# Two-layer pooling and latent-attention trunk with gated per-layer embeddings

A Trainium2 kernel in Tile, and a series of changes to it. Each change is traced through the code, then its result is given.

The kernel keeps activations transposed, 128 channels by 256 tokens, and streams 406 weight chunks on `nc.sync` into 4 `raw` buffers, each cut into high and low halves in 8 `hl` buffers. TensorE accumulates high and low products in single-bank `ps` tiles; ScalarE and VectorE split operands, evacuate banks and apply norms, gates and softmax. `rstd_steps` turns sums of squares into a reciprocal root per token and broadcasts it over partitions. Layer 0 runs the pooling mixer and layer 1 latent attention over 16 heads, and `mixer_end` closes each layer with the residual, the gate and the projection. Tile inserts the waits from the tiles each instruction reads and writes, while `InOrder` pins TensorE, and at times ScalarE and VectorE, to program order.

## The reference

~~~python
import jax, jax.numpy as jnp
from jax import lax
import numpy as np
D_MODEL = 2048
BATCH = 1
SEQ = 256
DEPTH = 2
PLE_DIM = 256
POOL_EXPAND = 2
E_POOL = POOL_EXPAND * D_MODEL
POOL_WINDOWS = (2, 4, 8, 16)
N_POOL_GROUPS = len(POOL_WINDOWS)
G_POOL = E_POOL // N_POOL_GROUPS
N_HEADS = D_MODEL // 128
Q_RANK = 512
KV_RANK = 512
NOPE_DIM = 128
ROPE_DIM = 64
V_DIM = 128
QK_DIM = NOPE_DIM + ROPE_DIM
E_MLA = N_HEADS * V_DIM
ROPE_THETA = 10000.0
Q_BLOCK = 128
SM_SCALE = QK_DIM ** -0.5
NEG_INF = -1e30
EPS = 1e-6
N_POOL_LAYERS = (DEPTH + 1) // 2
N_MLA_LAYERS = DEPTH // 2
MLA_IN_DIM = Q_RANK + KV_RANK + ROPE_DIM + E_MLA
kernel_name = "hybrid_pool_mla_sandwich_ple"
def rms_norm(x, g):
    xf = x.astype(jnp.float32)
    y = xf * lax.rsqrt(jnp.mean(xf * xf, axis=-1, keepdims=True) + EPS)
    return (y * g.astype(jnp.float32)).astype(x.dtype)
def rope(x, cos, sin):
    x1, x2 = jnp.split(x.astype(jnp.float32), 2, axis=-1)
    out = jnp.concatenate([x1 * cos - x2 * sin, x2 * cos + x1 * sin], axis=-1)
    return out.astype(x.dtype)
def pool_mixer(xn, w_in, w_group, scale, w_out):
    B, S, _ = xn.shape
    z = xn @ w_in
    u, g = jnp.split(z, 2, axis=-1)
    uf = u.astype(jnp.float32)
    csum = jnp.concatenate([jnp.zeros((B, 1, E_POOL), jnp.float32), jnp.cumsum(uf, axis=1)], axis=1)
    t = jnp.arange(S)
    pooled = []
    for j, w in enumerate(POOL_WINDOWS):
        sl = slice(j * G_POOL, (j + 1) * G_POOL)
        c = csum[:, :, sl]
        lagged = jnp.concatenate([jnp.zeros((B, w - 1, G_POOL), jnp.float32), c[:, :S - w + 1]], axis=1)
        count = jnp.minimum(t + 1, w).astype(jnp.float32)[None, :, None]
        pooled.append((c[:, 1:] - lagged) / count - uf[:, :, sl])
    pooled = jnp.stack(pooled, axis=2).astype(xn.dtype)
    mixed = jnp.einsum('bsgc,gcd->bsgd', pooled, w_group).reshape(B, S, E_POOL)
    return (mixed * scale * jax.nn.silu(g)) @ w_out
def causal_block_attention(q, k, v):
    B, S, H, Dq = q.shape
    nb = S // Q_BLOCK
    qb = q.reshape(B, nb, Q_BLOCK, H, Dq).transpose(1, 0, 2, 3, 4)
    kpos = jnp.arange(S)
    def one_block(args):
        qi, blk = args
        qpos = blk * Q_BLOCK + jnp.arange(Q_BLOCK)
        s = jnp.einsum('bqhd,bkhd->bhqk', qi, k, preferred_element_type=jnp.float32) * SM_SCALE
        s = jnp.where(kpos[None, :] <= qpos[:, None], s, NEG_INF)
        pr = jax.nn.softmax(s, axis=-1).astype(v.dtype)
        return jnp.einsum('bhqk,bkhd->bqhd', pr, v)
    out = lax.map(one_block, (qb, jnp.arange(nb)))
    return out.transpose(1, 0, 2, 3, 4).reshape(B, S, H, V_DIM)
def mla_mixer(xn, cos, sin, w_in, q_norm, w_uq, kv_norm, w_ukv, w_out):
    B, S, _ = xn.shape
    z = xn @ w_in
    q_lat = z[..., :Q_RANK]
    kv_lat = z[..., Q_RANK:Q_RANK + KV_RANK]
    k_pe = z[..., Q_RANK + KV_RANK:Q_RANK + KV_RANK + ROPE_DIM]
    g = z[..., Q_RANK + KV_RANK + ROPE_DIM:]
    q = (rms_norm(q_lat, q_norm) @ w_uq).reshape(B, S, N_HEADS, QK_DIM)
    kv = (rms_norm(kv_lat, kv_norm) @ w_ukv).reshape(B, S, N_HEADS, NOPE_DIM + V_DIM)
    q_nope, q_pe = q[..., :NOPE_DIM], q[..., NOPE_DIM:]
    k_nope, v = kv[..., :NOPE_DIM], kv[..., NOPE_DIM:]
    q_pe = rope(q_pe, cos[:, :, None, :], sin[:, :, None, :])
    k_pe = rope(k_pe, cos, sin)
    q = jnp.concatenate([q_nope, q_pe], axis=-1)
    k = jnp.concatenate([k_nope, jnp.broadcast_to(k_pe[:, :, None, :], (B, S, N_HEADS, ROPE_DIM))], axis=-1)
    o = causal_block_attention(q, k, v).reshape(B, S, E_MLA)
    return (o * jax.nn.silu(g)) @ w_out
def setup_inputs(seed: int = 0) -> dict:
    key = jax.random.key(seed)
    ks = jax.random.split(key, 24)
    f32 = jnp.float32
    def nrm(k, shape, fan_in):
        return jax.random.normal(k, shape, f32) * (fan_in ** -0.5)
    def gain(k, shape):
        return 1.0 + 0.02 * jax.random.normal(k, shape, f32)
    offs = jax.random.randint(ks[2], (BATCH, 1), 0, 1024, dtype=jnp.int32)
    positions = offs + jnp.arange(SEQ, dtype=jnp.int32)[None, :]
    return {
        "x": jax.random.normal(ks[0], (BATCH, SEQ, D_MODEL), f32),
        "p": jax.random.normal(ks[1], (DEPTH, BATCH, SEQ, PLE_DIM), f32),
        "positions": positions,
        "pre_norm": gain(ks[3], (DEPTH, D_MODEL)),
        "post_norm": gain(ks[4], (DEPTH, D_MODEL)),
        "pool_w_in": nrm(ks[5], (N_POOL_LAYERS, D_MODEL, 2 * E_POOL), D_MODEL),
        "pool_w_group": nrm(ks[6], (N_POOL_LAYERS, N_POOL_GROUPS, G_POOL, G_POOL), G_POOL),
        "pool_scale": gain(ks[7], (N_POOL_LAYERS, E_POOL)),
        "pool_w_out": nrm(ks[8], (N_POOL_LAYERS, E_POOL, D_MODEL), E_POOL),
        "mla_w_in": nrm(ks[9], (N_MLA_LAYERS, D_MODEL, MLA_IN_DIM), D_MODEL),
        "mla_q_norm": gain(ks[10], (N_MLA_LAYERS, Q_RANK)),
        "mla_w_uq": nrm(ks[11], (N_MLA_LAYERS, Q_RANK, N_HEADS * QK_DIM), Q_RANK),
        "mla_kv_norm": gain(ks[12], (N_MLA_LAYERS, KV_RANK)),
        "mla_w_ukv": nrm(ks[13], (N_MLA_LAYERS, KV_RANK, N_HEADS * (NOPE_DIM + V_DIM)), KV_RANK),
        "mla_w_out": nrm(ks[14], (N_MLA_LAYERS, E_MLA, D_MODEL), E_MLA),
        "ple_norm": gain(ks[15], (DEPTH, D_MODEL)),
        "ple_w_gate": nrm(ks[16], (DEPTH, D_MODEL, D_MODEL), D_MODEL),
        "ple_w_proj": nrm(ks[17], (DEPTH, PLE_DIM, D_MODEL), PLE_DIM),
    }
def reference(x, p, positions, pre_norm, post_norm, pool_w_in, pool_w_group, pool_scale, pool_w_out,
              mla_w_in, mla_q_norm, mla_w_uq, mla_kv_norm, mla_w_ukv, mla_w_out,
              ple_norm, ple_w_gate, ple_w_proj):
    inv_freq = ROPE_THETA ** (-jnp.arange(0, ROPE_DIM, 2, dtype=jnp.float32) / ROPE_DIM)
    ang = positions.astype(jnp.float32)[..., None] * inv_freq
    cos, sin = jnp.cos(ang), jnp.sin(ang)
    h = x
    for i in range(DEPTH):
        xn = rms_norm(h, pre_norm[i])
        j = i // 2
        if i % 2 == 0:
            out = pool_mixer(xn, pool_w_in[j], pool_w_group[j], pool_scale[j], pool_w_out[j])
        else:
            out = mla_mixer(xn, cos, sin, mla_w_in[j], mla_q_norm[j], mla_w_uq[j],
                            mla_kv_norm[j], mla_w_ukv[j], mla_w_out[j])
        h = h + rms_norm(out, post_norm[i])
        gate = jax.nn.sigmoid(rms_norm(h, ple_norm[i]) @ ple_w_gate[i])
        h = h + (p[i] @ ple_w_proj[i]) * gate
    return h
_drawn_inputs = setup_inputs
def setup_inputs(seed=0):
    import zlib
    import numpy as np
    out = dict(_drawn_inputs(seed))
    spreads = {}
    factors = {'post_norm': 2.795,
     'pool_scale': 3.28,
     'mla_q_norm': 5.408,
     'mla_kv_norm': 4.137,
     'ple_norm': 22.946}
    for name, (base, spread) in spreads.items():
        noise = np.random.default_rng([zlib.crc32(name.encode()), seed]).standard_normal(out[name].shape)
        drawn = base * np.exp(spread * noise) if base else spread * noise
        out[name] = __import__('jax').numpy.asarray(drawn.astype(out[name].dtype))
    for name, factor in factors.items():
        out[name] = (out[name] * factor).astype(out[name].dtype)
    return out
~~~

## The kernel

This version passes the check below.

~~~python
from contextlib import ExitStack
import numpy as np
import concourse.bass as bass
import concourse.tile as tile
from concourse import mybir
from concourse._compat import with_exitstack
F32 = mybir.dt.float32
F32R = mybir.dt.float32r
I32 = mybir.dt.int32
AF = mybir.ActivationFunctionType
ALU = mybir.AluOpType
AX = mybir.AxisListType
P = 128
D = 2048
T = 256
KD = D // P
E = 4096
GW = 1024
WINDOWS = (2, 4, 8, 16)
PLE = 256
H = 16
RQ = 512
RKV = 512
ROPE = 64
NOPE = 128
VD = 128
SM_SCALE = float((NOPE + ROPE) ** -0.5)
NEG = -1e30
EPS = 1e-6
THETA = 10000.0
PAD = 16
CH = 8
SLOTS = 52
N_TILES = 3248
KO_POOL = 4
RUN = 16
KO_GATE = 5
N_FREE = 2
KO_LAT = 5
KO_OUT = 5
TWO_PI = 6.283185307179586
C1 = 6.28125
C2 = 0.0019350051879882812
C3 = TWO_PI - C1 - C2
MAGIC = 12582912.0
V_PRE = (0, 80)
V_POST = (16, 96)
V_PLE = (32, 112)
V_SCALE = 48
V_Q = 128
V_KV = 132
NV = 136
K_INV = 0
K_SGN = 1
K_EDGE = (2, 3, 6, 13)
K_ZERO = 28
K_MASK = K_ZERO + P
K_ID = K_MASK + P
NK = K_ID + P
def _matrices(inp):
    mi = inp["mla_w_in"][0]
    kpe = mi[:, RQ + RKV : RQ + RKV + ROPE]
    uq = inp["mla_w_uq"][0].reshape(RQ, H, NOPE + ROPE)
    ukv = inp["mla_w_ukv"][0].reshape(RKV, H, NOPE + VD)
    w = {
        "pool_in": inp["pool_w_in"][0],
        "lat": mi[:, : RQ + RKV],
        "kpe": np.concatenate([kpe, kpe], 1),
        "mla_g": mi[:, RQ + RKV + ROPE :],
        "q_pe": uq[:, :, NOPE:].reshape(RQ, H * ROPE),
        "q_no": uq[:, :, :NOPE].reshape(RQ, H * NOPE),
        "k_no": ukv[:, :, :NOPE].reshape(RKV, H * NOPE),
        "v": ukv[:, :, NOPE:].reshape(RKV, H * VD),
        "out0": inp["pool_w_out"][0],
        "out1": inp["mla_w_out"][0],
    }
    for g in range(4):
        w[f"mix{g}"] = inp["pool_w_group"][0, g]
    for layer in range(2):
        w[f"proj{layer}"] = inp["ple_w_proj"][layer]
        w[f"gate{layer}"] = inp["ple_w_gate"][layer]
    return w
def _pack(inp, order):
    w = _matrices(inp)
    out = np.empty((N_TILES // CH, P, CH * P), np.float32)
    for i, (name, k, m) in enumerate(order):
        c, j = divmod(i, CH)
        out[c, :, j * P : (j + 1) * P] = w[name][k * P : (k + 1) * P, m * P : (m + 1) * P]
    return out
def _consts():
    c = np.zeros((P, NK), np.float32)
    inv = (THETA ** (-np.arange(0, ROPE, 2, dtype=np.float64) / ROPE)).astype(np.float32)
    c[:, K_INV] = np.tile(inv, 4)
    c[:, K_SGN] = np.tile(np.repeat(np.float32([-1.0, 1.0]), 32), 2)
    for w, at in zip(WINDOWS, K_EDGE):
        c[:, at : at + w - 1] = (w / np.arange(1, w, dtype=np.float64)).astype(np.float32)
    c[:, K_ID : K_ID + P] = np.eye(P, dtype=np.float32)
    q, k = np.arange(P)[:, None], np.arange(P)[None, :]
    c[:, K_MASK : K_MASK + P] = np.where(k <= q, 0.0, NEG).astype(np.float32)
    return c
@with_exitstack
def tile_trunk(ctx: ExitStack, tc: tile.TileContext, ws, xp, pp, pos, vec, cst, outT):
    nc = tc.nc
    n_chunks = ws.shape[0]
    one = ctx.enter_context(tc.tile_pool(name="one", bufs=1))
    wp = ctx.enter_context(tc.tile_pool(name="wp", bufs=1))
    ap = ctx.enter_context(tc.tile_pool(name="ap", bufs=1))
    psp = ctx.enter_context(tc.tile_pool(name="psp", bufs=8, space=bass.MemoryType.PSUM))
    uid = [0]
    def nm(s):
        uid[0] += 1
        return f"{s}_{uid[0]}"
    class InOrder:
        def __init__(self, engine, on):
            self.engine, self.on = engine, on
        def __getattr__(self, op):
            def emit(*a, **k):
                i = getattr(self.engine, op)(*a, **k)
                if self.on:
                    tc.keep_in_program_order(i)
            return emit
    pe, act, dve = InOrder(nc.tensor, True), InOrder(nc.scalar, False), InOrder(nc.vector, False)
    def in_order(on):
        act.on = dve.on = on
    def act_tile(dt=F32R):
        return ap.tile([P, 2 * T], dt, tag="act", name=nm("act"), bufs=SLOTS)
    halves = {}
    def f_tile(kind):
        t = halves.pop(kind, None)
        if t is not None:
            return t[:, T:]
        t = halves[kind] = act_tile(F32)
        return t[:, :T]
    def own_tile(tag, bufs):
        return ap.tile([P, T], F32, tag=tag, name=nm(tag), bufs=bufs)
    def tmp_tile():
        return own_tile("tmp", 6)
    def ps_tile():
        return psp.tile([P, 2 * T], F32, tag="ps", name=nm("ps"))
    class Weights:
        AHEAD_LOAD = 8
        AHEAD_SPLIT = 6
        def __init__(self):
            self.order = []
            self.raw, self.hl = {}, {}
            self.loaded = self.cut_to = 0
            self.rate = 2
        def load(self):
            c = self.loaded
            self.loaded += 1
            t = self.raw[c] = wp.tile([P, CH * P], F32, tag="raw", name=nm("raw"), bufs=4)
            for r in self.pieces(c):
                nc.sync.dma_start(t[:, r], ws[c][:, r])
        def cut(self):
            c = self.cut_to
            self.cut_to += 1
            hl = self.hl[c] = wp.tile([P, 2, CH * P], F32R, tag="hl", name=nm("hl"), bufs=8)
            for r in self.pieces(c):
                act.copy(hl[:, 0, r], self.raw[c][:, r])
            self.finish(c - 1)
        def finish(self, c):
            t = self.raw.pop(c, None)
            if t is not None:
                hl = self.hl[c]
                for r in self.pieces(c):
                    dve.tensor_tensor(hl[:, 1, r], t[:, r], hl[:, 0, r].bitcast(F32), ALU.subtract)
        def pieces(self, c):
            n = 2 if c < 2 else 1
            s = CH * P // n
            return [slice(i * s, (i + 1) * s) for i in range(n)]
        def run_ahead(self, n):
            c = len(self.order) // CH
            for _ in range(n):
                if self.cut_to < min(n_chunks, c + min(self.AHEAD_SPLIT, c) + 1):
                    self.cut()
        def take(self, *tiles):
            c, j = divmod(len(self.order), CH)
            n = len(tiles)
            assert j + n <= CH
            if j == 0:
                self.hl.pop(c - 1, None)
                while self.loaded < min(n_chunks, c + self.AHEAD_LOAD + 1):
                    self.load()
                while self.cut_to <= c:
                    self.cut()
                self.finish(c)
                self.run_ahead(self.rate)
            self.order += tiles
            r = slice(j * P, (j + n) * P)
            return self.hl[c][:, 0, r], self.hl[c][:, 1, r]
    W = Weights()
    vs = one.tile([P, NV], F32, name="vs")
    cs = one.tile([P, NK], F32, name="cs")
    ident = cs[:, K_ID : K_ID + P]
    ones = one.tile([P, P], F32, name="ones")
    nc.gpsimd.memset(ones, 1.0)
    mean_d = one.tile([P, 1], F32, name="mean_d")
    nc.gpsimd.memset(mean_d, 1.0 / D)
    mean_r = one.tile([P, 1], F32, name="mean_r")
    nc.gpsimd.memset(mean_r, 1.0 / RQ)
    def col(i):
        return vs[:, i : i + 1]
    def split(src, gain=None):
        t = act_tile()
        if gain is None:
            act.copy(t[:, :T], src)
            dve.tensor_tensor(t[:, T:], src, t[:, :T].bitcast(F32), ALU.subtract)
        else:
            act.activation(t[:, :T], src, AF.Copy, scale=gain)
            dve.scalar_tensor_tensor(
                t[:, T:], src, gain, t[:, :T].bitcast(F32), ALU.mult, ALU.subtract
            )
        return t
    def burst(steps, between=None):
        steps = [(ps, x, W.take(w), first, last) for ps, x, w, first, last in steps]
        for ps, x, (hi, _), first, _ in steps:
            pe.matmul(ps, hi, x, start=first, stop=False)
        if between:
            between()
        for ps, x, (_, lo), _, last in steps:
            pe.matmul(ps[:, :T], lo, x[:, :T], start=False, stop=last)
    def linear(xs, name, m, between=None):
        ps = ps_tile()
        n = len(xs)
        for a in range(0, n, RUN):
            burst(
                [(ps, xs[k], (name, k, m), k == 0, k == n - 1) for k in range(a, min(n, a + RUN))],
                between if a + RUN >= n else None,
            )
        return ps
    def mm_short(ps, x, w, first, last):
        hi, lo = W.take(w)
        pe.matmul(ps, hi, x[:, :T], start=first, stop=False)
        pe.matmul(ps, hi, x[:, T:], start=False, stop=False)
        pe.matmul(ps, lo, x[:, :T], start=False, stop=last)
    def linear_short(xs, name, m, halfway=None):
        ps = ps_tile()[:, :T]
        for k, x in enumerate(xs):
            if k == len(xs) // 2 and halfway:
                halfway()
            mm_short(ps, x, (name, k, m), k == 0, k == len(xs) - 1)
        return ps
    def outer_step(pss, x, name, k, n):
        burst([(ps, x, (name, k, m), k == 0, k == n - 1) for m, ps in enumerate(pss)])
    def whole(ps, out):
        t = tmp_tile()
        act.copy(t, ps[:, T:])
        dve.tensor_tensor(out, ps[:, :T], t, ALU.add)
        return out
    def add_square(acc, t, first):
        if first:
            act.activation(acc, t, AF.Square)
        else:
            s = tmp_tile()
            act.activation(s, t, AF.Square)
            dve.tensor_tensor(acc, acc, s, ALU.add)
    def rstd_steps(groups, mean):
        n = 2 * len(groups)
        def small(dt=F32):
            return ap.tile([P, 4], dt, tag="small", name=nm("small"), bufs=8)[:, :n]
        ps = ps_tile()
        for g, accs in enumerate(groups):
            for b in range(2):
                c = 2 * g + b
                pe.matmul(ps[:, c : c + 1], accs[0][:, b * P : (b + 1) * P], mean, start=True, stop=True)
        m = small()
        dve.tensor_scalar(m, ps[:, :n], EPS, None, ALU.add)
        y = small(I32)
        dve.tensor_scalar(y, m.bitcast(I32), -0.5, 1597463007.0, ALU.mult, ALU.add)
        y = y.bitcast(F32)
        for _ in range(3):
            t, u, z = small(), small(), small()
            dve.tensor_tensor(t, y, y, ALU.mult)
            dve.scalar_tensor_tensor(u, t, -0.5, m, ALU.mult, ALU.mult)
            dve.scalar_tensor_tensor(z, u, 1.5, y, ALU.add, ALU.mult)
            y = z
        yield None
        ps = ps_tile()
        rs = []
        for g in range(len(groups)):
            for b in range(2):
                c = 2 * g + b
                o = g * T + b * P
                pe.transpose(ps[:, o : o + P], y[:, c : c + 1].to_broadcast([P, P]), ident)
        for g in range(len(groups)):
            r = own_tile("rstd", 3)
            act.copy(r, ps[:, g * T : (g + 1) * T])
            rs.append(r)
        yield rs
    in_order(True)
    W.rate = 0
    early = one.tile([P, 1], F32, name="early")
    act.activation(early, mean_d, AF.Copy, scale=mean_r)
    x_t = []
    def load_x(queue, j):
        t = act_tile(F32)
        x_t.extend([t[:, :T], t[:, T:]])
        queue.dma_start(t, xp[:, 2 * j : 2 * j + 2, :])
    t = act_tile(F32)
    x_t += [t[:, :T], t[:, T:]]
    nc.sync.dma_start(t[:, :T], xp[:, 0, :])
    nc.sync.dma_start(vs, vec)
    W.load()
    nc.sync.dma_start(t[:, T:], xp[:, 1, :])
    for j in range(1, 4):
        load_x(nc.sync, j)
        W.load()
    u_buf = [one.tile([P, PAD + T], F32, name=f"u{i}") for i in range(2)]
    for t in u_buf:
        nc.gpsimd.memset(t[:, :PAD], 0.0)
    n_u = [0]
    def pooled(ps, rs, g):
        w = WINDOWS[g]
        u = u_buf[n_u[0] % len(u_buf)]
        n_u[0] += 1
        t = whole(ps, tmp_tile())
        dve.tensor_tensor(u[:, PAD:], t, rs, ALU.mult)
        s, n = u, PAD + T
        step = 1
        while step < w:
            z = ap.tile([P, PAD + T], F32, tag="win", name=nm("win"), bufs=2)
            lo = 2 * step - 1
            dve.tensor_tensor(z[:, lo:], s[:, lo:], s[:, lo - step : n - step], ALU.add)
            s = z
            step *= 2
        e = K_EDGE[g]
        dve.tensor_tensor(
            s[:, PAD : PAD + w - 1], s[:, PAD : PAD + w - 1], cs[:, e : e + w - 1], ALU.mult
        )
        d = tmp_tile()
        dve.scalar_tensor_tensor(d, s[:, PAD:], 1.0 / w, u[:, PAD:], ALU.mult, ALU.subtract)
        return split(d)
    def silu_gate(ps, rs):
        t = whole(ps, tmp_tile())
        dve.tensor_tensor(t, t, rs, ALU.mult)
        s = f_tile("sg")
        act.activation(s, t, AF.Silu)
        return s
    xs, pss = [], [ps_tile() for _ in range(KO_POOL)]
    for k in range(KD):
        xs.append(split(x_t[k], col(V_PRE[0] + k)))
        outer_step(pss, xs[k], "pool_in", k, KD)
        if len(x_t) < D // P:
            load_x(act, len(x_t) // 2)
        if k == KD // 2:
            nc.sync.dma_start(cs, cst)
        if k == 12:
            W.rate = 1
    acc = [own_tile("acc", 4) for _ in range(2)]
    W.rate = 2
    for k in range(KD):
        add_square(acc[k % 2], x_t[k], k < 2)
        if k % 4 == 1:
            W.run_ahead(1)
    dve.tensor_tensor(acc[0], acc[0], acc[1], ALU.add)
    rs = None
    gated = []
    for g in range(4):
        pl = []
        if g == 0:
            st = rstd_steps([acc[:1]], mean_d)
            def bcast():
                nonlocal rs
                [rs] = next(st)
            pss.append(linear(xs, "pool_in", KO_POOL))
            pss.append(linear(xs, "pool_in", KO_POOL + 1, lambda: next(st)))
            pss.append(linear(xs, "pool_in", KO_POOL + 2, bcast))
            in_order(False)
            for ps in pss:
                pl.append(pooled(ps, rs, g))
        while len(pl) < 8:
            pl.append(pooled(linear(xs, "pool_in", 8 * g + len(pl)), rs, g))
        sg = [silu_gate(linear(xs, "pool_in", 32 + 8 * g + i), rs) for i in range(8)]
        for i in range(8):
            ps = linear(pl, f"mix{g}", i)
            t = whole(ps, tmp_tile())
            dve.scalar_tensor_tensor(t, t, col(V_SCALE + 8 * g + i), sg[i], ALU.mult, ALU.mult)
            gated.append(split(t))
    def load_p(layer):
        t = act_tile(F32)
        nc.sync.dma_start(t, pp[layer])
        return [split(t[:, :T]), split(t[:, T:])]
    def load_h():
        h = []
        for j in range(KD // 2):
            t = act_tile(F32)
            nc.sync.dma_start(t, xp[:, 2 * j : 2 * j + 2, :])
            h += [t[:, :T], t[:, T:]]
        return h
    pi = ap.tile([P, T], I32, tag="tmp", name="pi", bufs=6)
    nc.gpsimd.dma_start(pi, pos.partition_broadcast(P))
    cosT = one.tile([P, T], F32, name="cosT")
    sinT = one.tile([P, T], F32, name="sinT")
    def angles():
        a, n, nh, r = (tmp_tile() for _ in range(4))
        dve.tensor_copy(a, pi)
        dve.tensor_scalar(a, a, cs[:, K_INV : K_INV + 1], None, ALU.mult)
        dve.tensor_scalar(n, a, 1.0 / TWO_PI, MAGIC, ALU.mult, ALU.add)
        dve.tensor_scalar(n, n, -MAGIC, None, ALU.add)
        dve.tensor_scalar(nh, n, MAGIC * 4096.0, None, ALU.add)
        dve.tensor_scalar(nh, nh, -MAGIC * 4096.0, None, ALU.add)
        dve.tensor_tensor(n, n, nh, ALU.subtract)
        for c in (C1, C2, C3):
            for q in (nh, n):
                dve.scalar_tensor_tensor(a, q, -c, a, ALU.mult, ALU.add)
        pi_f = float(np.nextafter(np.float32(np.pi), np.float32(0)))
        dve.tensor_scalar(a, a, pi_f, -pi_f, ALU.min, ALU.max)
        act.activation(sinT, a, AF.Sin, scale=cs[:, K_SGN : K_SGN + 1])
        dve.tensor_scalar(r, a, -1.0, None, ALU.mult)
        dve.tensor_tensor(r, r, a, ALU.max)
        dve.tensor_scalar(r, r, -1.0, TWO_PI / 4, ALU.mult, ALU.add)
        act.activation(cosT, r, AF.Sin)
    def mixer_end(layer, src, h, pss):
        name = f"out{layer}"
        o, acc, sq = [], own_tile("acc", 4), None
        for m in range(KD):
            if m == 4:
                ps_ = load_p(layer)
            if m == 6 and h is None:
                h = load_h()
            if m == 8 and layer == 0:
                angles()
            gain = col(V_POST[layer] + m)
            t = f_tile("o")
            o.append(t)
            if m == KD - 1:
                ps = linear_short(src, name, m)
                sq = tmp_tile()
                act.activation(sq, ps, AF.Square)
                act.activation(t, ps, AF.Copy, scale=gain)
                continue
            whole(pss[m] if m < len(pss) else linear(src, name, m), t)
            add_square(acc, t, m == 0)
            act.activation(t, t, AF.Copy, scale=gain)
        proj = []
        def proj_tiles(n):
            for _ in range(n):
                t = f_tile("proj")
                act.copy(t, linear_short(ps_, f"proj{layer}", len(proj)))
                proj.append(t)
        in_order(True)
        W.rate = 0
        dve.tensor_tensor(acc, acc, sq, ALU.add)
        proj_tiles(2)
        st = rstd_steps([[acc]], mean_d)
        next(st)
        proj_tiles(2)
        W.run_ahead(1)
        proj_tiles(3)
        [rs] = next(st)
        acc2 = [own_tile("acc", 4) for _ in range(2)]
        xs, pss, ts = [], [], []
        for i in range(KD + 2):
            if i < KD:
                t = tmp_tile()
                ts.append(t)
                dve.tensor_tensor(t, o[i], rs, ALU.mult)
            if 1 <= i <= KD:
                k = i - 1
                dve.tensor_tensor(h[k], h[k], ts[k], ALU.add)
                xs.append(act_tile())
                act.activation(xs[k][:, :T], h[k], AF.Copy, scale=col(V_PLE[layer] + k))
                if k < 2:
                    proj_tiles(2)
            if i >= 2:
                k = i - 2
                if k == 0:
                    pss = [ps_tile() for _ in range(KO_GATE)]
                dve.scalar_tensor_tensor(
                    xs[k][:, T:], h[k], col(V_PLE[layer] + k), xs[k][:, :T].bitcast(F32), ALU.mult, ALU.subtract
                )
                outer_step(pss, xs[k], f"gate{layer}", k, KD)
                if k == 6:
                    W.rate = 1
        for m in range(N_FREE):
            pss[m] = whole(pss[m], f_tile("z"))
        for k in range(KD):
            add_square(acc2[k % 2], h[k], k < 2)
            if k % 3 == 0:
                W.run_ahead(1)
            if k % 2 == 1 and len(proj) < KD:
                proj_tiles(1)
        dve.tensor_tensor(acc2[0], acc2[0], acc2[1], ALU.add)
        W.rate = 2
        nxt = []
        st = rstd_steps([acc2[:1]], mean_d)
        rs2 = None
        def bcast():
            nonlocal rs2
            [rs2] = next(st)
        for f in (None, lambda: next(st), bcast):
            pss.append(linear(xs, f"gate{layer}", len(pss), f))
        in_order(False)
        for m in range(KD):
            z = tmp_tile()
            if m < N_FREE:
                ps = pss[m]
            elif m < KD - 1:
                ps = whole(pss[m] if m < len(pss) else linear(xs, f"gate{layer}", m), z)
            else:
                ps = linear_short(xs, f"gate{layer}", m)
            n = P if layer == 1 and m == KD - 1 else T
            parts = [slice(i, i + n) for i in range(0, T, n)]
            for c in parts:
                dve.tensor_tensor(z[:, c], ps[:, c], rs2[:, c], ALU.mult)
                act.activation(z[:, c], z[:, c], AF.Sigmoid)
            for c in parts:
                dve.tensor_tensor(z[:, c], proj[m][:, c], z[:, c], ALU.mult)
                dve.tensor_tensor(h[m][:, c], h[m][:, c], z[:, c], ALU.add)
            if layer == 0:
                nxt.append(split(h[m], col(V_PRE[1] + m)))
            else:
                for c in parts:
                    nc.sync.dma_start(outT[m][:, c], h[m][:, c])
        return h, nxt
    h, xs = mixer_end(0, gated, None, [])
    def rope(x, out):
        sw = tmp_tile()
        for b in range(4):
            s = b ^ 1
            act.copy(sw[32 * b : 32 * b + 32, :], x[32 * s : 32 * s + 32, :])
        t = tmp_tile()
        dve.tensor_tensor(t, x, cosT, ALU.mult)
        dve.tensor_tensor(sw, sw, sinT, ALU.mult)
        dve.tensor_tensor(out, t, sw, ALU.add)
        return out
    pss = [ps_tile() for _ in range(KO_LAT)]
    for k in range(KD):
        outer_step(pss, xs[k], "lat", k, KD)
    acc = [own_tile("acc", 4) for _ in range(2)]
    for k in range(KD):
        add_square(acc[k % 2], h[k], k < 2)
    dve.tensor_tensor(acc[0], acc[0], acc[1], ALU.add)
    st = rstd_steps([acc[:1]], mean_d)
    rs = None
    def bcast():
        nonlocal rs
        [rs] = next(st)
    pss.append(linear(xs, "lat", KO_LAT))
    pss.append(linear(xs, "lat", KO_LAT + 1, lambda: next(st)))
    pss.append(linear(xs, "lat", KO_LAT + 2, bcast))
    lat, accs = [], [own_tile("acc", 4), own_tile("acc", 4)]
    def latent(m):
        ps = pss[m] if m < len(pss) else linear(xs, "lat", m)
        t = whole(ps, tmp_tile())
        z = f_tile("lat")
        dve.tensor_tensor(z, t, rs, ALU.mult)
        add_square(accs[m // 4], z, m % 4 == 0)
        lat.append(z)
    for m in range(8):
        latent(m)
    def normed(i, r, gain):
        out = []
        for m in range(4):
            z = lat[4 * i + m]
            dve.tensor_tensor(z, z, r, ALU.mult)
            out.append(split(z, col(gain + m)))
        return out
    t = whole(linear(xs, "kpe", 0), tmp_tile())
    kraw = f_tile("k")
    dve.tensor_tensor(kraw, t, rs, ALU.mult)
    kro = f_tile("k")
    rope(kraw, kro)
    def with_split(x, a, b):
        n = b - a
        t = act_tile()[:, : 2 * n] if n == T else f_tile("parts").bitcast(F32R)
        act.copy(t[:, :n], x[:, a:b])
        dve.tensor_tensor(t[:, n:], x[:, a:b], t[:, :n].bitcast(F32), ALU.subtract)
        return x, (t[:, :n], t[:, n:])
    _, kpe = with_split(kro, 0, T)
    sg = []
    def gates(n):
        for _ in range(n):
            sg.append(silu_gate(linear(xs, "mla_g", len(sg)), rs))
    gates(3)
    st = rstd_steps([[a] for a in accs], mean_r)
    next(st)
    gates(2)
    r_q, r_kv = next(st)
    ql = normed(0, r_q, V_Q)
    kvl = normed(1, r_kv, V_KV)
    qr = []
    def halves_of(r):
        u = act_tile()
        for i in range(2):
            own, other = slice(64 * i, 64 * i + 64), slice(64 - 64 * i, 128 - 64 * i)
            c = slice(T * i, T * i + T)
            act.copy(u[own, c], r[own, :])
            dve.tensor_tensor(u[other, c], r[own, :], u[own, c].bitcast(F32), ALU.subtract)
        return u
    def rope_q(n):
        for _ in range(n):
            if len(qr) < H // 2:
                t = whole(linear(ql, "q_pe", len(qr)), tmp_tile())
                qr.append(halves_of(rope(t, tmp_tile())))
    gates(1)
    while len(sg) < H:
        gates(1)
        rope_q(1)
    v = {}
    BLOCKS = ((0, P), (P, 2 * P))
    def values(g):
        pss = [ps_tile(), ps_tile()]
        for k in range(4):
            hi, lo = W.take(*[("v", k, 4 * g + i) for i in range(4)])
            for b, ps in enumerate(pss):
                xh = kvl[k][:, b * P : (b + 1) * P]
                xl = kvl[k][:, T + b * P : T + (b + 1) * P]
                pe.matmul(ps, xh, hi, start=k == 0, stop=False)
                pe.matmul(ps, xl, hi, start=False, stop=False)
                pe.matmul(ps, xh, lo, start=False, stop=k == 3)
        hi, lo = act_tile(), act_tile()
        act.copy(hi, pss[0])
        dve.tensor_tensor(lo, pss[0], hi.bitcast(F32), ALU.subtract)
        t = act_tile(F32)
        act.copy(t, pss[1])
        v[g] = (hi, lo), t
    def product(out, a, b, first, last):
        (ah, al), (bh, bl) = a, b
        pe.matmul(out, ah, bh, start=first, stop=False)
        pe.matmul(out, ah, bl, start=False, stop=False)
        pe.matmul(out, al, bh, start=False, stop=last)
    def scores(h, qn, kn):
        ps = ps_tile()
        (qf, qs), (kf, ks) = qn, kn
        q = qr[h // 2][:, T * (h % 2) : T * (h % 2) + T]
        pe.matmul(ps[:, :P], qf[:, :P], kf[:, :P], start=True, stop=False)
        for k in kpe:
            pe.matmul(ps[:, :P], q[:, :P], k[:, :P], start=False, stop=False)
        d = ps[:, P : 3 * P]
        product(d, qs, ks, False, False)
        for i, k in enumerate(kpe):
            pe.matmul(d, q[:, P:], k, start=False, stop=i == 1)
        mx = ap.tile([P, 2], F32, tag="mx", name=nm("mx"), bufs=4)
        sm = ap.tile([P, 2], F32, tag="mx", name=nm("mx"), bufs=4)
        pr = act_tile(F32)
        for b, (o, n) in enumerate(BLOCKS):
            dve.tensor_tensor_reduce(
                pr[:, o : o + n], ps[:, o : o + n], cs[:, K_ID - n : K_ID], 1.0, -3e38,
                ALU.add, ALU.max, mx[:, b : b + 1],
            )
        dve.tensor_scalar(mx, mx, -SM_SCALE, None, ALU.mult)
        for b, (o, n) in enumerate(BLOCKS):
            act.activation(
                pr[:, o : o + n], pr[:, o : o + n], AF.Exp,
                bias=mx[:, b : b + 1], scale=SM_SCALE, accum_out=sm[:, b : b + 1],
            )
        dve.reciprocal(sm, sm)
        for b, (o, n) in enumerate(BLOCKS):
            dve.tensor_scalar(
                pr[:, o : o + n], pr[:, o : o + n], sm[:, b : b + 1], None, ALU.mult
            )
        return pr
    def flip(pr):
        ps = ps_tile()
        for b in range(3):
            pe.transpose(ps[:, b * P : (b + 1) * P], pr[:, b * P : (b + 1) * P], ident)
        t, f = act_tile(), f_tile("pt")
        act.copy(t[:, :T], ps[:, :T])
        act.copy(f[:, :P], ps[:, T : 3 * P])
        dve.tensor_tensor(t[:, T:], ps[:, :T], t[:, :T].bitcast(F32), ALU.subtract)
        return (t[:, :T], t[:, T:]), f[:, :P]
    def attend(h, pt):
        po = ps_tile()[:, :T]
        g, c = divmod(h, 4)
        vc = slice(c * VD, (c + 1) * VD)
        vs_, vf = v[g]
        product(po, [t[:, vc] for t in vs_], pt[0], True, False)
        pe.matmul(po[:, P:], vf[:, vc], pt[1], start=False, stop=True)
        z = tmp_tile()
        dve.tensor_tensor(z, po, sg[h], ALU.mult)
        return split(z)
    gated = []
    pss = None
    n_out = 0
    def out_steps(n):
        nonlocal n_out
        for _ in range(n):
            outer_step(pss, gated[n_out], "out1", n_out, H)
            n_out += 1
    qn, kn, prs, pts = {}, {}, {}, {}
    for i in range(H + 4):
        if i < H:
            if i % 4 == 0:
                values(i // 4)
            qn[i] = with_split(whole(linear(ql, "q_no", i), f_tile("qn")), P, T)
            kn[i] = with_split(whole(linear(kvl, "k_no", i), f_tile("kn")), 0, T)
        else:
            if i == H:
                pss = [ps_tile() for _ in range(KO_OUT)]
            out_steps(3)
        if 3 <= i < H + 3:
            pts[i - 3] = flip(prs.pop(i - 3))
        if i >= 4:
            gated.append(attend(i - 4, pts.pop(i - 4)))
        if 1 <= i <= H:
            prs[i - 1] = scores(i - 1, qn.pop(i - 1), kn.pop(i - 1))
    out_steps(H - n_out)
    mixer_end(1, gated, h, pss)
    assert len(W.order) == N_TILES
    return W.order
def kernel(**inputs):
    import concourse.bacc as bacc
    from concourse.bass_utils import run_bass_kernel_spmd
    a = {n: np.asarray(v) for n, v in inputs.items()}
    def vec(x):
        return x.reshape(-1, P).T
    vecs = [
        a["pre_norm"][0], a["post_norm"][0], a["ple_norm"][0], a["pool_scale"][0],
        a["pre_norm"][1], a["post_norm"][1], a["ple_norm"][1], a["mla_q_norm"][0], a["mla_kv_norm"][0],
    ]
    arrays = {
        "xp": np.ascontiguousarray(a["x"][0].T.reshape(KD, P, T).transpose(1, 0, 2)),
        "pp": np.ascontiguousarray(a["p"][:, 0].transpose(0, 2, 1).reshape(2, 2, P, T).transpose(0, 2, 1, 3)),
        "pos": np.ascontiguousarray(a["positions"].reshape(T)),
        "vec": np.ascontiguousarray(np.concatenate([vec(x) for x in vecs], 1)),
        "cst": _consts(),
    }
    nc = bacc.Bacc("TRN2", target_bir_lowering=False, num_devices=1)
    ws = nc.dram_tensor("ws", (N_TILES // CH, P, CH * P), F32, kind="ExternalInput").ap()
    aps = [
        nc.dram_tensor(n, x.shape, mybir.dt.from_np(x.dtype), kind="ExternalInput").ap()
        for n, x in arrays.items()
    ]
    out = nc.dram_tensor("outT", (KD, P, T), F32, kind="ExternalOutput").ap()
    with tile.TileContext(nc, schedule_with_timeline_sim=True) as tc:
        order = tile_trunk(tc, ws, *aps, out)
    arrays["ws"] = _pack(a, order)
    r = run_bass_kernel_spmd(nc, [arrays], core_ids=[0])
    o = r.results[0]["outT"].reshape(D, T)
    return np.ascontiguousarray(o.T).reshape(1, T, D)
~~~

## The check

Each version is built for the chip and then run in the instruction-level simulator with its race detector on. The run must end, and the outputs must be finite and agree with the reference within bounds. A version can fail by a data race (a PSUM bank conflict among them), a semaphore race, a deadlock, NaN or inf, wrong values, a read of memory that it has not written, or a refusal by the build. The simulator fills memory that was never written with NaN and refuses most reads of bytes that still belong to an earlier tile. Tile gives a tile its slot at its first write; tiles of one tag take their slots in the order in which the code first writes them, while other ready work may be reordered; a deadlock over slots is found when the kernel is built.

## Change 1, to the kernel above

~~~diff
--- before.py
+++ after.py
@@ -211,14 +211,21 @@
                 t[:, T:], src, gain, t[:, :T].bitcast(F32), ALU.mult, ALU.subtract
             )
         return t
+    wide = [False]
     def burst(steps, between=None):
         steps = [(ps, x, W.take(w), first, last) for ps, x, w, first, last in steps]
-        for ps, x, (hi, _), first, _ in steps:
-            pe.matmul(ps, hi, x, start=first, stop=False)
-        if between:
-            between()
-        for ps, x, (_, lo), _, last in steps:
-            pe.matmul(ps[:, :T], lo, x[:, :T], start=False, stop=last)
+        wide[0] |= any(first for _, _, _, first, _ in steps)
+        for i in range(2):
+            for ps, x, (hi, lo), first, last in steps:
+                start, stop = first and i == 0, last and i == 1
+                if wide[0]:
+                    pe.matmul(ps, hi, x, start=start, stop=stop)
+                else:
+                    pe.matmul(ps[:, :T], lo, x[:, :T], start=start, stop=stop)
+            if i == 0:
+                wide[0] = not wide[0]
+                if between:
+                    between()
     def linear(xs, name, m, between=None):
         ps = ps_tile()
         n = len(xs)
@@ -230,6 +237,7 @@
         return ps
     def mm_short(ps, x, w, first, last):
         hi, lo = W.take(w)
+        wide[0] = False
         pe.matmul(ps, hi, x[:, :T], start=first, stop=False)
         pe.matmul(ps, hi, x[:, T:], start=False, stop=False)
         pe.matmul(ps, lo, x[:, :T], start=False, stop=last)
@@ -347,7 +355,6 @@
         if k == 12:
             W.rate = 1
     acc = [own_tile("acc", 4) for _ in range(2)]
-    W.rate = 2
     for k in range(KD):
         add_square(acc[k % 2], x_t[k], k < 2)
         if k % 4 == 1:
@@ -362,6 +369,7 @@
             def bcast():
                 nonlocal rs
                 [rs] = next(st)
+                W.rate = 2
             pss.append(linear(xs, "pool_in", KO_POOL))
             pss.append(linear(xs, "pool_in", KO_POOL + 1, lambda: next(st)))
             pss.append(linear(xs, "pool_in", KO_POOL + 2, bcast))
@@ -472,22 +480,23 @@
                 outer_step(pss, xs[k], f"gate{layer}", k, KD)
                 if k == 6:
                     W.rate = 1
-        for m in range(N_FREE):
-            pss[m] = whole(pss[m], f_tile("z"))
         for k in range(KD):
             add_square(acc2[k % 2], h[k], k < 2)
-            if k % 3 == 0:
+            if k in (1, 4, 7, 10):
                 W.run_ahead(1)
-            if k % 2 == 1 and len(proj) < KD:
+            if k == 4:
+                for m in range(N_FREE):
+                    pss[m] = whole(pss[m], f_tile("z"))
+            if k % 2 == 1 and k > 4 and len(proj) < KD:
                 proj_tiles(1)
         dve.tensor_tensor(acc2[0], acc2[0], acc2[1], ALU.add)
-        W.rate = 2
         nxt = []
         st = rstd_steps([acc2[:1]], mean_d)
         rs2 = None
         def bcast():
             nonlocal rs2
             [rs2] = next(st)
+            W.rate = 2
         for f in (None, lambda: next(st), bcast):
             pss.append(linear(xs, f"gate{layer}", len(pss), f))
         in_order(False)
@@ -510,8 +519,8 @@
             if layer == 0:
                 nxt.append(split(h[m], col(V_PRE[1] + m)))
             else:
-                for c in parts:
-                    nc.sync.dma_start(outT[m][:, c], h[m][:, c])
+                for c, queue in zip(parts, (nc.sync, nc.scalar)):
+                    queue.dma_start(outT[m][:, c], h[m][:, c])
         return h, nxt
     h, xs = mixer_end(0, gated, None, [])
     def rope(x, out):
@@ -601,6 +610,7 @@
     BLOCKS = ((0, P), (P, 2 * P))
     def values(g):
         pss = [ps_tile(), ps_tile()]
+        wide[0] = True
         for k in range(4):
             hi, lo = W.take(*[("v", k, 4 * g + i) for i in range(4)])
             for b, ps in enumerate(pss):
@@ -636,14 +646,13 @@
         pr = act_tile(F32)
         for b, (o, n) in enumerate(BLOCKS):
             dve.tensor_tensor_reduce(
-                pr[:, o : o + n], ps[:, o : o + n], cs[:, K_ID - n : K_ID], 1.0, -3e38,
-                ALU.add, ALU.max, mx[:, b : b + 1],
+                pr[:, o : o + n], ps[:, o : o + n], cs[:, K_ID - n : K_ID], -SM_SCALE, 3e38,
+                ALU.add, ALU.min, mx[:, b : b + 1],
             )
-        dve.tensor_scalar(mx, mx, -SM_SCALE, None, ALU.mult)
         for b, (o, n) in enumerate(BLOCKS):
             act.activation(
                 pr[:, o : o + n], pr[:, o : o + n], AF.Exp,
-                bias=mx[:, b : b + 1], scale=SM_SCALE, accum_out=sm[:, b : b + 1],
+                bias=mx[:, b : b + 1], scale=-1.0, accum_out=sm[:, b : b + 1],
             )
         dve.reciprocal(sm, sm)
         for b, (o, n) in enumerate(BLOCKS):
~~~

The change lets `burst` alternate its `hi` and `lo` passes through a `wide` flag, shifts `W.rate`, `z` and `proj` steps, splits the last output over two queues, and takes negated, scaled scores in `scores`. Two things are to be checked: whether every accumulation group still opens with a full-width `hi` matmul carrying `start`, and whether `pr`, `mx` and the `Exp` scale agree in sign and factor.

`burst` first runs `wide[0] |= any(first for _, _, _, first, _ in steps)`. In `linear` only `k == 0` is `first`, the leading step of its first burst; `outer_step` gives every bank the same `k`. With the flag true, pass `i == 0` issues `pe.matmul(ps, hi, x, start=start, stop=stop)` over all 512 columns, and the flip sends the second pass through `lo`. A burst whose flag is still false after that line has no `first`: its `lo` pass adds to columns already written, and its `hi` pass follows. Each pass runs once, and every group that `burst` opens starts at full width.

In `scores`, `pr` becomes `-SM_SCALE` times score plus mask, and `ALU.min` from 3e38 makes `mx` equal `-SM_SCALE` times the row maximum. `Exp` takes `-1.0 * pr + mx`, the scaled score minus its maximum. A masked `pr` is about 7.2e28, so its exponent is about -7.2e28 and its weight zero.

Eleven `proj` tiles are made before the `acc2` loop and five at k = 5, 7, 9, 11, 13, which is all 16. The two `parts` of output tile 15 pair with two queues.

Verdict: it passes the check.

Result: the version passed the check.

## Change 2, to the kernel above

~~~diff
--- before.py
+++ after.py
@@ -53,10 +53,9 @@
 K_INV = 0
 K_SGN = 1
 K_EDGE = (2, 3, 6, 13)
-K_ZERO = 28
-K_MASK = K_ZERO + P
-K_ID = K_MASK + P
-NK = K_ID + P
+K_ID = 28
+K_MASK = K_ID + P
+NK = K_MASK + P
 def _matrices(inp):
     mi = inp["mla_w_in"][0]
     kpe = mi[:, RQ + RKV : RQ + RKV + ROPE]
@@ -261,8 +260,12 @@
         ps = ps_tile()
         for g, accs in enumerate(groups):
             for b in range(2):
-                c = 2 * g + b
-                pe.matmul(ps[:, c : c + 1], accs[0][:, b * P : (b + 1) * P], mean, start=True, stop=True)
+                for i, acc in enumerate(accs):
+                    c = 2 * g + b
+                    pe.matmul(
+                        ps[:, c : c + 1], acc[:, b * P : (b + 1) * P], mean,
+                        start=i == 0, stop=i == len(accs) - 1,
+                    )
         m = small()
         dve.tensor_scalar(m, ps[:, :n], EPS, None, ALU.add)
         y = small(I32)
@@ -281,7 +284,7 @@
             for b in range(2):
                 c = 2 * g + b
                 o = g * T + b * P
-                pe.transpose(ps[:, o : o + P], y[:, c : c + 1].to_broadcast([P, P]), ident)
+                pe.matmul(ps[:, o : o + P], y[:, c : c + 1].to_broadcast([P, P]), ident, start=c == 0, stop=c == n - 1)
         for g in range(len(groups)):
             r = own_tile("rstd", 3)
             act.copy(r, ps[:, g * T : (g + 1) * T])
@@ -352,13 +355,17 @@
         add_square(acc[k % 2], x_t[k], k < 2)
         if k % 4 == 1:
             W.run_ahead(1)
-    dve.tensor_tensor(acc[0], acc[0], acc[1], ALU.add)
+    maskr = one.tile([P, 2, P], F32R, name="maskr")
+    for b in range(2):
+        act.copy(maskr[:, b, :], cs[:, K_MASK : K_MASK + P])
+    identr = one.tile([P, P], F32R, name="identr")
+    act.copy(identr, ident)
     rs = None
     gated = []
     for g in range(4):
         pl = []
         if g == 0:
-            st = rstd_steps([acc[:1]], mean_d)
+            st = rstd_steps([acc], mean_d)
             def bcast():
                 nonlocal rs
                 [rs] = next(st)
@@ -480,10 +487,9 @@
                 W.run_ahead(1)
             if k % 2 == 1 and len(proj) < KD:
                 proj_tiles(1)
-        dve.tensor_tensor(acc2[0], acc2[0], acc2[1], ALU.add)
         W.rate = 2
         nxt = []
-        st = rstd_steps([acc2[:1]], mean_d)
+        st = rstd_steps([acc2], mean_d)
         rs2 = None
         def bcast():
             nonlocal rs2
@@ -567,7 +573,14 @@
         act.copy(t[:, :n], x[:, a:b])
         dve.tensor_tensor(t[:, n:], x[:, a:b], t[:, :n].bitcast(F32), ALU.subtract)
         return x, (t[:, :n], t[:, n:])
-    _, kpe = with_split(kro, 0, T)
+    kpe = []
+    for b in range(2):
+        t = f_tile("kpe")
+        o = P // 2 * (1 - b)
+        nc.gpsimd.memset(t[o : o + P // 2, :], 0.0)
+        i = P // 2 * b
+        act.copy(t[i : i + P // 2, :], kro[i : i + P // 2, :])
+        kpe.append(with_split(t, 0, T))
     sg = []
     def gates(n):
         for _ in range(n):
@@ -580,19 +593,11 @@
     ql = normed(0, r_q, V_Q)
     kvl = normed(1, r_kv, V_KV)
     qr = []
-    def halves_of(r):
-        u = act_tile()
-        for i in range(2):
-            own, other = slice(64 * i, 64 * i + 64), slice(64 - 64 * i, 128 - 64 * i)
-            c = slice(T * i, T * i + T)
-            act.copy(u[own, c], r[own, :])
-            dve.tensor_tensor(u[other, c], r[own, :], u[own, c].bitcast(F32), ALU.subtract)
-        return u
     def rope_q(n):
         for _ in range(n):
             if len(qr) < H // 2:
                 t = whole(linear(ql, "q_pe", len(qr)), tmp_tile())
-                qr.append(halves_of(rope(t, tmp_tile())))
+                qr.append(with_split(rope(t, f_tile("qr")), P, T))
     gates(1)
     while len(sg) < H:
         gates(1)
@@ -623,26 +628,23 @@
     def scores(h, qn, kn):
         ps = ps_tile()
         (qf, qs), (kf, ks) = qn, kn
-        q = qr[h // 2][:, T * (h % 2) : T * (h % 2) + T]
+        (rf, rs_), (pf, ps_) = qr[h // 2], kpe[h % 2]
         pe.matmul(ps[:, :P], qf[:, :P], kf[:, :P], start=True, stop=False)
-        for k in kpe:
-            pe.matmul(ps[:, :P], q[:, :P], k[:, :P], start=False, stop=False)
+        pe.matmul(ps[:, :P], rf[:, :P], pf[:, :P], start=False, stop=False)
         d = ps[:, P : 3 * P]
         product(d, qs, ks, False, False)
-        for i, k in enumerate(kpe):
-            pe.matmul(d, q[:, P:], k, start=False, stop=i == 1)
+        product(d, rs_, ps_, False, False)
+        diagonals = ps.rearrange("p (b t) -> p b t", b=2)[:, :, :P]
+        pe.matmul(diagonals, identr, maskr, start=False, stop=True)
         mx = ap.tile([P, 2], F32, tag="mx", name=nm("mx"), bufs=4)
         sm = ap.tile([P, 2], F32, tag="mx", name=nm("mx"), bufs=4)
         pr = act_tile(F32)
         for b, (o, n) in enumerate(BLOCKS):
-            dve.tensor_tensor_reduce(
-                pr[:, o : o + n], ps[:, o : o + n], cs[:, K_ID - n : K_ID], 1.0, -3e38,
-                ALU.add, ALU.max, mx[:, b : b + 1],
-            )
+            dve.tensor_reduce(mx[:, b : b + 1], ps[:, o : o + n], AX.X, ALU.max)
         dve.tensor_scalar(mx, mx, -SM_SCALE, None, ALU.mult)
         for b, (o, n) in enumerate(BLOCKS):
             act.activation(
-                pr[:, o : o + n], pr[:, o : o + n], AF.Exp,
+                pr[:, o : o + n], ps[:, o : o + n], AF.Exp,
                 bias=mx[:, b : b + 1], scale=SM_SCALE, accum_out=sm[:, b : b + 1],
             )
         dve.reciprocal(sm, sm)
~~~

The change adds the causal mask by a matmul of `identr` and `maskr`, pads `kpe` per head, sums both accumulators inside `rstd_steps`, and broadcasts its result by matmul. Two things are to be checked: whether the `diagonals` matmul adds `maskr` to exactly the diagonal score blocks of `ps`, and whether each zero-padded `kpe` tile leaves only its own head's rows of `qr`.

`ps[:, :P]` holds queries 0-127 against keys 0-127, and `d = ps[:, P : 3 * P]` holds queries 128-255 against keys 0-255. `diagonals` cuts the 512 columns into two runs of 256 and keeps the first 128 of each: columns 0-127 and 256-383. The latter are keys 128-255 of `d`. Identity times `maskr` thus adds 0 or `NEG` on exactly the two diagonal blocks. Only the bank's first matmul has `start=True`; by the Trainium skill's PSUM page this clears the written bits, so the first product overwrites `d` and later ones, mask included, accumulate.

The `kpe` weight repeats its 64 columns. For `b = 0` rows 64-127 are zeroed and rows 0-63 copied; `b = 1` is the reverse. Each `qr` tile has its even head in rows 0-63 and its odd head in rows 64-127, so `kpe[h % 2]` multiplies the other head by zero.

In `rstd_steps`, `acc[0]` opens each column's group and `acc[1]` closes it. The broadcast matmuls use disjoint 128-column blocks, so blocks after `c == 0` find clear bits and overwrite.

Verdict: it passes the check.

Result: the version passed the check.

## Change 3, on top of change 1

~~~diff
--- before.py
+++ after.py
@@ -652,7 +652,7 @@
         for b, (o, n) in enumerate(BLOCKS):
             act.activation(
                 pr[:, o : o + n], pr[:, o : o + n], AF.Exp,
-                bias=mx[:, b : b + 1], scale=-1.0, accum_out=sm[:, b : b + 1],
+                bias=mx[:, b : b + 1], scale=SM_SCALE, accum_out=sm[:, b : b + 1],
             )
         dve.reciprocal(sm, sm)
         for b, (o, n) in enumerate(BLOCKS):
~~~

The change sets the scale of the `Exp` activation in `scores` to `SM_SCALE`, leaving the `tensor_tensor_reduce` before it as it stands. Two things are to be checked: whether the scale applied to `pr` and the bias `mx` together form the scaled score minus its row maximum, and whether masked entries of `pr` become zero after `Exp`.

`tensor_tensor_reduce` still uses `-SM_SCALE, 3e38` with `ALU.add, ALU.min`. It leaves `pr` as `-SM_SCALE` times score plus mask, and `mx` as `-SM_SCALE` times the row maximum. The Trainium skill's page on ScalarE activation LUTs gives the operation as func(scale * in + bias), so `Exp` now receives `SM_SCALE * pr + mx`. The score enters with factor -1/192 while the maximum enters with -0.0722. They form no difference, and the sign on the score is reversed.

`_consts` puts `NEG`, -1e30, wherever `k > q`. There `pr` is about +7.2e28, and multiplying by 0.0722 gives about 5.2e27. The bias is negligible beside that, and fp32 `exp` overflows just above 88. Those entries become infinity instead of zero.

This already happens in the first block, `b = 0`, columns 0-127 of `pr`: row 0 has 127 masked entries, row 1 has 126, and only row 127 has none. The `Exp` output is therefore non-finite for the first head, and `accum_out` carries infinity into `sm` as well.

Verdict: it produces NaN or inf.

Result: the version produced NaN or inf.

~~~text
NonfiniteError: dt.float32@act_1648_9268_set:[[512, 128], [1, 128]]_acted has 8128 nonfinite elements, 49.609375%
~~~

## Change 4, on top of change 1

~~~diff
--- before.py
+++ after.py
@@ -519,8 +519,8 @@
             if layer == 0:
                 nxt.append(split(h[m], col(V_PRE[1] + m)))
             else:
-                for c, queue in zip(parts, (nc.sync, nc.scalar)):
-                    queue.dma_start(outT[m][:, c], h[m][:, c])
+                for c in parts:
+                    nc.sync.dma_start(outT[m][:, c], h[m][:, c])
         return h, nxt
     h, xs = mixer_end(0, gated, None, [])
     def rope(x, out):
@@ -646,13 +646,14 @@
         pr = act_tile(F32)
         for b, (o, n) in enumerate(BLOCKS):
             dve.tensor_tensor_reduce(
-                pr[:, o : o + n], ps[:, o : o + n], cs[:, K_ID - n : K_ID], -SM_SCALE, 3e38,
-                ALU.add, ALU.min, mx[:, b : b + 1],
+                pr[:, o : o + n], ps[:, o : o + n], cs[:, K_ID - n : K_ID], 1.0, -3e38,
+                ALU.add, ALU.max, mx[:, b : b + 1],
             )
+        dve.tensor_scalar(mx, mx, -SM_SCALE, None, ALU.mult)
         for b, (o, n) in enumerate(BLOCKS):
             act.activation(
                 pr[:, o : o + n], pr[:, o : o + n], AF.Exp,
-                bias=mx[:, b : b + 1], scale=-1.0, accum_out=sm[:, b : b + 1],
+                bias=mx[:, b : b + 1], scale=SM_SCALE, accum_out=sm[:, b : b + 1],
             )
         dve.reciprocal(sm, sm)
         for b, (o, n) in enumerate(BLOCKS):
~~~

The change issues both halves of the last output tile on `nc.sync` and has `scores` reduce unscaled scores by maximum, scale `mx`, and apply `Exp` with `SM_SCALE`. Two things are to be checked: whether `pr`, `mx` and the `Exp` scale agree in sign and factor, and whether the output DMAs cover every column of `h[m]` after its final add.

`tensor_tensor_reduce` now has factor 1.0 and `ALU.max` from -3e38, so `pr` is score plus mask and each column of `mx` is its block's row maximum. `dve.tensor_scalar(mx, mx, -SM_SCALE, None, ALU.mult)` scales both columns before either `Exp` reads its bias, and Tile orders that read after the write. `Exp` receives `SM_SCALE * pr - SM_SCALE * max`: zero at the row maximum and negative elsewhere. A masked entry is -1e30, giving about -7.2e28 and a weight of zero. Each sum in `sm` contains exp(0) = 1, so its reciprocal is finite.

For m = 0 to 14, `n` is 256 and `parts` holds the single slice 0-255. For m = 15 of layer 1, `n` is 128 and the slices are 0-127 and 128-255. The loop over `parts` that ends in `dve.tensor_tensor(h[m][:, c], h[m][:, c], z[:, c], ALU.add)` precedes the loop that issues the DMAs, and each DMA reads the slice that add wrote, so Tile makes it wait. The slices are disjoint, cover all 256 columns once, and need no order between themselves on `nc.sync`.

Verdict: it passes the check.

Result: the version passed the check.

## Change 5, on top of change 4

~~~diff
--- before.py
+++ after.py
@@ -496,7 +496,6 @@
         def bcast():
             nonlocal rs2
             [rs2] = next(st)
-            W.rate = 2
         for f in (None, lambda: next(st), bcast):
             pss.append(linear(xs, f"gate{layer}", len(pss), f))
         in_order(False)
@@ -610,7 +609,6 @@
     BLOCKS = ((0, P), (P, 2 * P))
     def values(g):
         pss = [ps_tile(), ps_tile()]
-        wide[0] = True
         for k in range(4):
             hi, lo = W.take(*[("v", k, 4 * g + i) for i in range(4)])
             for b, ps in enumerate(pss):
~~~

The change removes the `W.rate = 2` assignment from `bcast` in `mixer_end` and the `wide[0] = True` assignment from `values`. Two things are to be checked: whether `W.take` still has every chunk cut and finished before use, with `raw` and `hl` slots recycling in order, and whether the next `burst` after `values` opens its group with the full-width `hi` pass.

At each chunk boundary `take` loads through chunk c + 8, cuts `while self.cut_to <= c`, calls `self.finish(c)`, and only then runs ahead by `rate`. Chunk c is therefore complete before its matmuls at any rate. In `mixer_end` the rate now stays at 1 after `k == 6`, one cut per chunk, which holds the lead. That lead is `cut_to` = c + 2 when the gate steps end, and four `W.run_ahead(1)` calls raise it to c + 6. `cut(c + 5)` has then emitted `finish(c + 4)`, which frees the `raw` slot that load c + 8 needs among 4. The `hl` slot it takes among 8 belonged to chunk c - 3, already consumed. Layer 1's `load_p` thus queues behind loads that can all proceed.

`values` calls `pe.matmul` itself, with `start=k == 0`, and never reads `wide`. The next burst is `linear(ql, "q_no", i)`, four steps with `first` at `k == 0`. Its `wide[0] |= any(...)` forces the flag true, so the group opens with `hi` over all 512 columns whatever value was left behind.

Verdict: it passes the check.

Result: the version passed the check.

## Change 6, on top of change 1

~~~diff
--- before.py
+++ after.py
@@ -369,7 +369,6 @@
             def bcast():
                 nonlocal rs
                 [rs] = next(st)
-                W.rate = 2
             pss.append(linear(xs, "pool_in", KO_POOL))
             pss.append(linear(xs, "pool_in", KO_POOL + 1, lambda: next(st)))
             pss.append(linear(xs, "pool_in", KO_POOL + 2, bcast))
~~~

The change removes the `W.rate = 2` assignment from the `bcast` of the pool layer, so the rate set earlier stays in force until `mixer_end`. Two things are to be checked: whether `W.take` cuts and finishes each chunk before its matmuls at that rate, and whether loads waiting for `raw` slots can always proceed without blocking the DMAs queued behind them.

`take` runs `while self.cut_to <= c: self.cut()` and `self.finish(c)` before it returns slices of `self.hl[c]`. Both halves of chunk c are therefore written ahead of its matmuls in program order, and `rate` only sets how many later chunks are cut early.

`W.rate` is 1 from `k == 12`. Chunk 7's take leaves `cut_to` at 9, the four `W.run_ahead(1)` calls at k = 1, 5, 9, 13 bring it to 13, and chunk 8's take makes it 14, which is c + 6. Each later chunk cuts exactly one more, so the lead stays 6. Load c + 8 reuses the `raw` slot of chunk c + 4, since there are 4 slots. `cut(c + 5)` in the same take emits `finish(c + 4)`, which releases it.

Behind these loads on `nc.sync` stand `cs`, then `load_p` and `load_h`. `cs` follows loads up to chunk 12, and chunk 12's slot is freed by `finish(8)`, emitted in `cut(9)` before any reader of `cs`. The other two are issued at m = 4 and m = 6, before `W.rate = 0`, with every earlier load already able to get its slot.

Verdict: it passes the check.

Result: the version passed the check.

## Change 7, on top of change 1

~~~diff
--- before.py
+++ after.py
@@ -646,9 +646,10 @@
         pr = act_tile(F32)
         for b, (o, n) in enumerate(BLOCKS):
             dve.tensor_tensor_reduce(
-                pr[:, o : o + n], ps[:, o : o + n], cs[:, K_ID - n : K_ID], -SM_SCALE, 3e38,
-                ALU.add, ALU.min, mx[:, b : b + 1],
+                pr[:, o : o + n], ps[:, o : o + n], cs[:, K_ID - n : K_ID], 1.0, -3e38,
+                ALU.add, ALU.max, mx[:, b : b + 1],
             )
+        dve.tensor_scalar(mx, mx, -SM_SCALE, None, ALU.mult)
         for b, (o, n) in enumerate(BLOCKS):
             act.activation(
                 pr[:, o : o + n], pr[:, o : o + n], AF.Exp,
~~~

The change makes the `tensor_tensor_reduce` in `scores` keep unscaled scores with a maximum and multiplies `mx` by `-SM_SCALE` afterwards, leaving the `Exp` call as it stands. Two things are to be checked: whether masked entries of `pr` become zero after `Exp`, and whether the scale of that `Exp` and the bias `mx` together form the scaled score minus its row maximum.

`_consts` stores `NEG`, -1e30, for `k > q`, and the reduce now multiplies score plus mask by 1.0. A masked entry of `pr` is therefore about -1e30. The unchanged call is `AF.Exp` with `scale=-1.0`, which turns it into +1e30 before the bias is added. fp32 `exp` overflows just above 88, so every masked entry becomes infinity instead of zero. In the first block, columns 0-127 of `pr`, row 0 has 127 such entries and row 126 still has one.

`mx` is `-SM_SCALE` times the row maximum after the added `tensor_scalar`. The argument for a visible key is thus minus the raw score minus 0.0722 times the maximum. The score has the wrong sign and lacks `SM_SCALE`, so the two terms form no difference. Visible entries with a strongly negative raw score overflow too, once minus the score exceeds 0.0722 times the maximum by more than about 88.

The first `Exp` of the first head already writes infinities into `pr` and sums them into `sm` through `accum_out`, before `dve.reciprocal` is reached.

Verdict: it produces NaN or inf.

Result: the version produced NaN or inf.

~~~text
NonfiniteError: dt.float32@act_1648_9268_set:[[512, 128], [1, 128]]_acted has 10606 nonfinite elements, 64.73388671875%
~~~

## Change 8, on top of change 2

~~~diff
--- before.py
+++ after.py
@@ -260,12 +260,8 @@
         ps = ps_tile()
         for g, accs in enumerate(groups):
             for b in range(2):
-                for i, acc in enumerate(accs):
-                    c = 2 * g + b
-                    pe.matmul(
-                        ps[:, c : c + 1], acc[:, b * P : (b + 1) * P], mean,
-                        start=i == 0, stop=i == len(accs) - 1,
-                    )
+                c = 2 * g + b
+                pe.matmul(ps[:, c : c + 1], accs[0][:, b * P : (b + 1) * P], mean, start=True, stop=True)
         m = small()
         dve.tensor_scalar(m, ps[:, :n], EPS, None, ALU.add)
         y = small(I32)
~~~

The change replaces the loop over `accs` in `rstd_steps` with a single matmul per column that reads `accs[0]` and both starts and stops its group. Two things are to be checked: whether `accs[0]` holds the complete sum of squares at every call of `rstd_steps`, and whether `start=True` on each column leaves the columns already finished in `ps` intact.

Every call now contributes only `accs[0]`. The mixer norm passes `[[acc]]`, one tile that receives all sixteen squares; the two latent groups pass one tile each; and the `lat` call adds `acc[1]` into `acc[0]` beforehand. The pool call passes `[acc]` and the gate call passes `[acc2]`, each holding two tiles. Their loops use `acc[k % 2]` and `acc2[k % 2]`, and no line joins the pair, because the version it starts from did so in the removed inner loop. `accs[0]` there holds the eight even tiles, 1024 of 2048 channels, while `mean_d` divides by 2048. The reciprocal root comes out about 1.41 times too large.

With `start=True` on each column, a later column clears the bank's written bits but not its data, as the Trainium skill's PSUM page states. The finished columns survive, so this place holds.

The enlarged `rs` is applied before `AF.Silu` in `silu_gate`, and the enlarged `rs2` before `AF.Sigmoid` in both layers. Neither function scales with its argument, so no later norm removes the factor. The outputs are finite but wrong.

Verdict: it gives wrong values.

Result: the version gave wrong values.

~~~text
output 0 (1, 256, 2048): relative error 3.057e-01 (under 2e-2 is asked for); farthest at (0, 211, 1287): -11.244025230407715 for -3.0185492038726807
~~~
